# A change to a kernel

A Trainium2 kernel in raw Bass. Each change is traced through the code before it is run; then its result is given, and at the end why.

## The inputs

From the reference program:

~~~python
D_MODEL = 1024
BATCH = 1
SEQ = 1024
DEPTH = 2
DEC_BATCH = 8
DEC_SEQ = 8
PAST_LEN = 8192
PAGE_SIZE = 128
N_MIXERS = 2
N_POOL_LAYERS = (DEPTH + 1) // 2
N_GLA_LAYERS = DEPTH // 2
EXPAND = 2
D_INNER = EXPAND * D_MODEL
POOL_WINDOWS = (2, 4, 8, 16)
N_POOL_GROUPS = len(POOL_WINDOWS)
POOL_GROUP = D_INNER // N_POOL_GROUPS
POOL_BUF = max(POOL_WINDOWS) - 1
GLA_HEADS = 4
GLA_DK = D_MODEL // 2
GLA_DV = D_INNER
GLA_HK = GLA_DK // GLA_HEADS
GLA_HV = GLA_DV // GLA_HEADS
GLA_RANK = 16
GLA_GATE_NORM = 16.0
GLA_CHUNK = 32
GLA_IN = 2 * GLA_DK + 2 * GLA_DV + GLA_RANK
EPS = 1e-6
F32 = jnp.float32
kernel_name = 'hybrid_pool_gla_adaln_step'
_drawn_inputs = setup_inputs
def setup_inputs(seed: int = 0) -> dict:
    key = jax.random.key(seed)
    ks = jax.random.split(key, 20)
    nrm = lambda k, s, sc: jax.random.normal(k, s, F32) * sc
    return {
        'x_prompt': nrm(ks[0], (BATCH, SEQ, D_MODEL), 1.0),
        'x_sample': nrm(ks[1], (DEC_BATCH, DEC_SEQ, D_MODEL), 1.0),
        'c_prompt': nrm(ks[2], (BATCH, D_MODEL), 1.0),
        'c_sample': nrm(ks[3], (DEC_BATCH, D_MODEL), 1.0),
        'state_pool': nrm(ks[4], (N_POOL_LAYERS, DEC_BATCH, POOL_BUF, D_INNER), 1.0),
        'state_gla': nrm(ks[5], (N_GLA_LAYERS, DEC_BATCH, GLA_HEADS, GLA_HK, GLA_HV), 1.0),
        'ada_w': nrm(ks[6], (DEPTH, D_MODEL, 3 * D_MODEL), 0.5 * D_MODEL ** -0.5),
        'ada_b': nrm(ks[7], (DEPTH, 3 * D_MODEL), 0.02),
        'norm_g': 1.0 + nrm(ks[8], (DEPTH, D_MODEL), 0.02),
        'pool_w_in': nrm(ks[9], (N_POOL_LAYERS, D_MODEL, 2 * D_INNER), D_MODEL ** -0.5),
        'pool_w_grp': nrm(ks[10], (N_POOL_LAYERS, N_POOL_GROUPS, POOL_GROUP, POOL_GROUP), POOL_GROUP ** -0.5),
        'pool_scale': 1.0 + nrm(ks[11], (N_POOL_LAYERS, D_INNER), 0.02),
        'pool_w_out': nrm(ks[12], (N_POOL_LAYERS, D_INNER, D_MODEL), D_INNER ** -0.5),
        'gla_w_in': nrm(ks[13], (N_GLA_LAYERS, D_MODEL, GLA_IN), D_MODEL ** -0.5),
        'gla_w_gate_up': nrm(ks[14], (N_GLA_LAYERS, GLA_RANK, GLA_DK), GLA_RANK ** -0.5),
        'gla_b_gate': nrm(ks[15], (N_GLA_LAYERS, GLA_DK), 0.1),
        'gla_norm_g': 1.0 + nrm(ks[16], (N_GLA_LAYERS, GLA_DV), 0.02),
        'gla_w_out': nrm(ks[17], (N_GLA_LAYERS, GLA_DV, D_MODEL), GLA_DV ** -0.5),
        'final_g': 1.0 + nrm(ks[18], (D_MODEL,), 0.02),
    }
def setup_inputs(seed=0):
    import zlib
    import numpy as np
    out = dict(_drawn_inputs(seed))
    spreads = {}
    factors = {'pool_scale': 8.0, 'gla_norm_g': 8.0, 'final_g': 2.896}
    for name, (base, spread) in spreads.items():
        noise = np.random.default_rng([zlib.crc32(name.encode()), seed]).standard_normal(out[name].shape)
        drawn = base * np.exp(spread * noise) if base else spread * noise
        out[name] = __import__('jax').numpy.asarray(drawn.astype(out[name].dtype))
    for name, factor in factors.items():
        out[name] = (out[name] * factor).astype(out[name].dtype)
    return out
~~~

## The kernel

This version passes the check below. Parts that the changes do not touch are left out, as marked.

~~~python
import concourse.bass as bass
from concourse import mybir
from contextlib import ExitStack
P = 128
D = 1024
DI = 2048
KD = D // P
NG = 4
GW = DI // NG
KG = GW // P
TP = 1024
NB = 8
TS = 8
NS = NB * TS
T = TP + NS
# ... lines 16 to 22 left out
NSUP = TP // SUP
EPS = 1e-6
NC_ = 1 + NB
NT = [(0, 364), (364, 362), (726, 362)]
N2P = TP - NT[2][0]
# ... lines 28 to 40 left out
        self.unit, self.slot, self.names, self.after = {}, {}, [], []
        self.set, self.place, self.in_set = [], [], [0, 0]
# ... lines 43 to 53 left out
def trunk(nc, x_prompt, x_sample, c_prompt, c_sample, state_pool, state_gla, ada_w, ada_b, norm_g,
# ... lines 55 to 57 left out
    f32, f32r, i8 = mybir.dt.float32, mybir.dt.float32r, mybir.dt.int8
    ACT, ALU = mybir.ActivationFunctionType, mybir.AluOpType
    ds = bass.ds
    PP, GP = Plan(POOL_PLAN), Plan(GLA_PLAN)
    ctx = ExitStack()
    with ctx:
        def sb(name, shape, dt=f32, stack=ctx):
            return stack.enter_context(nc.sbuf_tensor(name, shape, dt))
# ... lines 66 to 79 stand in the diff
        oT = sb("oT", [P, KG, T])
        stage = sb("stage", [P, 2, 1024])
# ... lines 82 to 88 stand in the diff
        hist = sb("hist", [NB * BUF, 2, P], stack=early)
# ... lines 90 to 95 stand in the diff
        w_gl_hi = sb("w_gl_hi", [P, KD, RANK], f32r, stack=low_rank)
        w_gl_lo = sb("w_gl_lo", [P, KD, RANK], f32r, stack=low_rank)
        low_rank.close()
        S = sb("S", [P, GW])
        qd = sb("qd", [P, SUP])
        qs = sb("qs", [P, SUP])
# ... lines 102 to 109 stand in the diff
        start = ExitStack()
        ada0_parts = sb("ada0", [P, 4, KG * T], stack=start)
        ada0 = [ada0_parts[:, i, 0:KD * 512].rearrange("p (k n) -> p k n", k=KD) for i in (0, 2, 1, 3)]
        start.close()
        end = ExitStack()
        y_rows = sb("y_rows", [P, NSUP + 1, D], stack=end)
        g_rows = sb("g_rows", [P, D], stack=end)
        squares = sb("squares", [P, D], stack=end)
        y_sum = sb("y_sum", [P, NSUP + 1], stack=end)
        y_rms = sb("y_rms", [P, NSUP + 1], stack=end)
        end.close()
        h_hi = sb("h_hi", [P, KD, T], f32r)
        h_lo = sb("h_lo", [P, KD, T], f32r)
        heads = ExitStack()
        qT = sb("qT", [P, T], stack=heads)
        kT = sb("kT", [P, T], stack=heads)
        L = sb("L", [P, T], stack=heads)
        Kp = sb("Kp", [P, 4, SUP], stack=heads)
# ... lines 128 to 135 stand in the diff
        start.close()
        between = ExitStack()
        sq_all = sb("sq_all", [P, KD, T], stack=between)
        between.close()
        a_hi = sb("a_hi", [P, KG, T], f32r)
# ... lines 141 to 147 stand in the diff
        rms_diag = G[:, 0:T]
        rms_row = G[:, 0:T]
        sqx = [PQ[:, i * 364:(i + 1) * 364] for i in range(4)]
        ht = [PQ[:, (4 + i) * 364:(5 + i) * 364] for i in range(2)]
        hto = [PQ[:, 6 * 364:7 * 364], G[:, KD * NS:KD * NS + 364]]
        hs = G[:, 0:KD * NS].rearrange("p (k t) -> p k t", k=KD)
        xrow = [G[:, 0:D], PQ[:, 0:D], PQ[:, 1300:1300 + D], SZ[:, 0:D], stage[:, 0, :]] + \
               [oT[:, i, 0:D] for i in range(KG)]
        rstd = SZ
# ... lines 157 to 163 stand in the diff
        psX = ctx.enter_context(nc.psum_tensor("psX", [P, 2, 512], f32))
        X = [psX[:, i, :] for i in range(2)]
        ps_y = [psA[:, 0:2, :], psB[:, 0:2, :], psX[:, :, :]]
        def sem(name):
            return ctx.enter_context(nc.semaphore(name))
# ... lines 169 to 182 left out
        chain_v, chain_a, chain_p = sem("chain_v"), sem("chain_a"), sem("chain_p")
# ... lines 184 to 208 left out
        smp_att, smp_attr, smp_kT, ksm_ready = sem("smp_att"), sem("smp_attr"), sem("smp_kT"), sem("ksm_ready")
        s0_loaded = [sem(f"s0_loaded{i}") for i in range(4)]
        s0_stored = [sem(f"s0_stored{i}") for i in range(4)]
        s0_ready, smp_upd = sem("s0_ready"), sem("smp_upd")
        S_stored = sem("S_stored")
        smp_o_done, smp_o_evac, smp_ksT = sem("smp_o_done"), sem("smp_o_evac"), sem("smp_ksT")
# ... lines 215 to 227 left out
        def split_slot(lay, plan, eng, g, j):
# ... lines 229 to 231 left out
            nc.scalar.activation(w_hi[:, j % 2, :], stage[:, j % 2, :], ACT.Copy).then_inc(lay.hi_done, 1)
        def lo_slots(lay, plan, eng, g, j):
            eng.wait_ge(lay.hi_done, g * plan.slots + j + 1)
            nc.gpsimd.tensor_tensor(w_lo[:, j % 2, :], stage[:, j % 2, :], w_hi[:, j % 2, :].bitcast(f32),
                                    ALU.subtract).then_inc(lay.lo_done, 1)
# ... lines 237 to 279 left out
        def h_vector(dve, r, mod, before):
            def low(i):
# ... lines 282 to 284 left out
                nc.vector.scalar_tensor_tensor(
                    out=h_lo[:, k, n0:n0 + w], in0=ht[(i // 2) % 2][:, 0:w], scalar=mod[:, k, 0:1],
                    in1=h_hi[:, k, n0:n0 + w].bitcast(f32), op0=ALU.add, op1=ALU.subtract).then_inc(h_ready, 1)
            def scaled_x(i):
# ... lines 289 to 292 left out
                nc.vector.scalar_tensor_tensor(
                    out=(hto if k % 2 else ht)[(i // 2) % 2][:, 0:w], in0=xT[:, k, n0:n0 + w],
                    scalar=mod[:, 8 + k, 0:1], in1=rstd[:, n0:n0 + w], op0=ALU.mult, op1=ALU.mult).then_inc(ht_ready, 1)
            for i in range(0, 24, 2):
                if i in before:
                    before[i]()
                if i == 16:
# ... lines 300 to 304 left out
                    nc.vector.tensor_tensor(h4, x_s, r_s, ALU.mult).then_inc(hs_ready, 1)
                    dve.wait_ge(hs_ready, 3 * r + 1)
                    nc.vector.tensor_tensor(h4, h4, a_s, ALU.mult).then_inc(hs_ready, 1)
                    dve.wait_ge(hs_ready, 3 * r + 2)
                    nc.vector.tensor_tensor(h4, h4, sh_s, ALU.add).then_inc(hs_ready, 1)
# ... lines 310 to 315 left out
            nc.vector.tensor_tensor(h_lo[:, :, TP:T], hs, h_hi[:, :, TP:T].bitcast(f32),
                                    ALU.subtract).then_inc(h_ready, 1)
        def h_pool(pool, r):
            for i in range(1, 24, 2):
# ... lines 320 to 322 left out
                nc.gpsimd.tensor_tensor(h_lo[:, k, n0:n0 + w], hto[(i // 2) % 2][:, 0:w],
                                        h_hi[:, k, n0:n0 + w].bitcast(f32), ALU.subtract).then_inc(h_odd_ready, 1)
        def h_scalar(act, r, mod, before):
# ... lines 326 to 337 left out
            nc.scalar.activation(h_hi[:, :, TP:T], hs, ACT.Copy).then_inc(hshi_ready, 1)
        def mod_finish(dve, r, mod, k0, k1):
            g_b = vecT[:, V_NG + 8 * r + k0:V_NG + 8 * r + k1].unsqueeze(2).broadcast_to([P, k1 - k0, NC_])
            nc.vector.scalar_tensor_tensor(out=mod[:, 8 + k0:8 + k1, :], in0=mod[:, 8 + k0:8 + k1, :], scalar=1.0,
                                           in1=g_b, op0=ALU.add, op1=ALU.mult).then_inc(mod_ready, 1)
# ... lines 343 to 378 left out
        def add_branch(dve, lay, plan, g, name, mod, chain):
            for half in range(2):
# ... lines 381 to 384 left out
                nc.vector.tensor_tensor(gs_tmp[:].rearrange("p (b t) -> p b t", b=NB),
                                        src[:, 2, N2P:N2P + NS].rearrange("p (b t) -> p b t", b=NB),
                                        mod[:, 16 + m, 1:NC_].unsqueeze(2).broadcast_to([P, NB, TS]),
                                        ALU.mult).then_inc(chain_v, 1)
# ... lines 389 to 395 left out
                nc.vector.tensor_tensor(xT[:, m, TP:T], xT[:, m, TP:T], gs_tmp[:], ALU.add).then_inc(chain_v, 1)
                chain[0] += 1
                dve.wait_ge(chain_v, chain[0])
        def gate_tile(dve, lay, plan, g, i, chain):
            u = plan.unit[f"Z{i}"]
            dve.wait_ge(lay.evac[plan.set[u]], evacs(plan, g, u))
            nc.vector.tensor_tensor(oT[:, i, :], oT[:, i, :], SZ[:], ALU.mult).then_inc(chain_v, 1)
# ... lines 403 to 407 left out
            nc.vector.tensor_tensor(a_lo[:, i, :], oT[:, i, :], a_hi[:, i, :].bitcast(f32),
                                    ALU.subtract).then_inc(lay.act_ready, 1)
            dve.wait_ge(lay.act_ready, g * KG + i + 1)
        def add_head(dve, g, name, chain):
            for half in range(2):
# ... lines 413 to 416 left out
                nc.vector.tensor_tensor(row[:, TP:T].rearrange("p (b t) -> p b t", b=NB),
                                        src[:, 2, N2P:N2P + NS].rearrange("p (b t) -> p b t", b=NB),
                                        mods[1][:, 16 + m, 1:NC_].unsqueeze(2).broadcast_to([P, NB, TS]),
                                        ALU.mult).then_inc(chain_v, 1)
# ... lines 421 to 426 left out
                nc.vector.tensor_tensor(row[:, TP:T], row[:, TP:T], rms_row[:, TP:T], ALU.mult).then_inc(chain_v, 1)
                chain[0] += 1
                dve.wait_ge(chain_v, chain[0])
                nc.vector.tensor_tensor(xT[:, m, :], xT[:, m, :], row, ALU.add).then_inc(L1.evac[GP.set[u]], 1)
# ... lines 431 to 448 left out
        def _(sp):
            sp.dma_start(c_rows[0:1, :], c_prompt).then_inc(c_loaded, 16)
            sp.dma_start(c_rows[1:NC_, :], c_sample).then_inc(c_loaded, 16)
# ... lines 452 to 462 left out
            for i, q in enumerate((0, 2, 1, 3, 4, 5)):
                dst = ada0[i] if i < 4 else ada0_gate[:, i - 4, :, :]
                sp.dma_start(dst, ada_v[0][:, :, q * 512:(q + 1) * 512]).then_inc(ada0_loaded[i], 16)
            sp.dma_start(new_pool_sample[0, :, 0:BUF - TS, :], state_pool[0, :, TS:BUF, :]).then_inc(copied, 16)
            with sp.Fori(0, NG) as g:
                def load(j):
# ... lines 469 to 471 left out
                    dst = stage[:, j % 2, :]
                    if name[0] in "UZ":
                        src = w_in0[:, :, ds(g * GW + (DI if name[0] == "Z" else 0) + i * P, P)]
                        dst = dst.rearrange("p (k n) -> p k n", k=KD)
                    else:
                        src = (w_grp if name[0] == "G" else w_out0)[:, ds(g * KG, KG), i * P:(i + 2) * P]
                        dst = dst.rearrange("p (k n) -> p k n", k=KG)
                    sp.dma_start(dst, src).then_inc(L0.w_loaded[j % 2], 16)
# ... lines 480 to 482 left out
                def load_hist(i):
                    wait_apart(sp, hist_T, g * KG + i + 1)
                    sp.dma_start(hist[:, i % 2, :], hist_v[:, ds(g * GW + i * P, P)]).then_inc(hist_loaded[i % 2], 16)
# ... lines 486 to 501 left out
            with sp.Fori(0, NG) as g:
# ... lines 503 to 515 left out
                def load(j):
                    slot_free(L1, GP, g, j, sp)
                    name = GP.names[j]
                    dst = stage[:, j % 2, :]
                    if name[0] == "O":
                        i = int(name[1])
                        src = w_out1[:, ds(g * KG, KG), i * P:(i + 2) * P]
                        dst = dst.rearrange("p (k n) -> p k n", k=KG)
                    else:
# ... lines 525 to 528 left out
                        dst = dst.rearrange("p (k n) -> p k n", k=KD)
                    sp.dma_start(dst, src).then_inc(L1.w_loaded[j % 2], 16)
# ... lines 531 to 547 left out
            sp.wait_ge(L1.act_ready, KG * NG)
            sp.dma_start(g_rows[:], final_g.unsqueeze(0).broadcast_to([P, D])).then_inc(g_rows_loaded, 16)
            for i in range(4):
                sp.wait_ge(s0_stored[i], 16 * (1 + 2 * NG))
            sp.wait_ge(S_stored, 16 * (1 + NG))
            for s in range(NSUP + 1):
                n = P if s < NSUP else NS
                sp.wait_ge(y_evac, s + 1)
                dst = y_prompt[0, s * P:(s + 1) * P, :] if s < NSUP else y_sample.rearrange("b t n -> (b t) n")
                sp.dma_start(dst, y_rows[0:n, s, :]).then_inc(y_stored, 16)
# ... lines 558 to 560 left out
        def _(pool):
            n = 0
            def link(ins):
                nonlocal n
                n += 1
                ins.then_inc(chain_p, 1)
                pool.wait_ge(chain_p, n)
            link(pool.memset(ident[:], 0.0))
            link(pool.affine_select(out=ident[:], in_=ident[:], compare_op=ALU.not_equal, fill=1.0, base=0,
                                    pattern=[[-1, P]], channel_multiplier=1))
            link(pool.memset(ones[:], 1.0))
# ... lines 572 to 588 stand in the diff
            for g in range(NG):
                w = 2 << g
                link(pool.memset(win_inv[:, g:g + 1], 1.0 / w))
                link(pool.memset(cnt_inv[:, g, :], 1.0 / w))
                for t in range(w - 1):
                    link(pool.memset(cnt_inv[:, g, t:t + 1], 1.0 / (t + 1)))
            link(pool.memset(eps[:], EPS))
# ... lines 596 to 599 left out
            with pool.Fori(0, NG) as g:
                for j in range(PP.slots):
                    lo_slots(L0, PP, pool, g, j)
            n0, w = NT[2]
            pool.wait_ge(x_final, 1)
            for k in range(KD):
                pool.tensor_tensor(sq_all[:, k, n0:n0 + w], xT[:, k, n0:n0 + w], xT[:, k, n0:n0 + w],
                                   ALU.mult).then_inc(sq_last_ready, 1)
            pool.wait_ge(wgl_hi, 1)
            pool.tensor_tensor(w_gl_lo[:], w_gl[:], w_gl_hi[:].bitcast(f32), ALU.subtract).then_inc(wgl_lo, 1)
# ... lines 610 to 612 left out
            with pool.Fori(0, NG) as g:
# ... lines 614 to 623 left out
                def square_sum(s):
# ... lines 625 to 627 left out
                    pool.tensor_tensor(q[:, 0:2 * n], q[:, 0:2 * n], q[:, 2 * n:4 * n], ALU.add).then_inc(chain_p, 1)
                    pool.wait_ge(chain_p, s + 1)
                    pool.tensor_tensor(q[:, 0:n], q[:, 0:n], q[:, n:2 * n], ALU.add).then_inc(osum_ready, 1)
# ... lines 631 to 646 left out
        def _(act):
            act.wait_ge(cT_done, 1)
            nc.scalar.activation(csT[:].rearrange("p k c -> p (k c)"), X[0][:, 0:KD * NC_], ACT.Silu).then_inc(cs_ready, 1)
            act.wait_ge(vT_done, 1)
            nc.scalar.activation(vecT[:], X[1][:, 0:NVEC], ACT.Copy).then_inc(vec_ready, 1)
            for s in range(NSUP + 1):
                n = P if s < NSUP else NS
                act.wait_ge(xT_done, s + 1)
                nc.scalar.activation(xT[:, :, s * P:s * P + n],
                                     ps[s % 2][:, 0:2, :].rearrange("p a (k t) -> p (a k) t", k=4)[:, :, 0:n],
                                     ACT.Copy).then_inc(xT_ready, 1)
# ... lines 658 to 675 left out
            with act.Fori(0, NG) as g:
                def u_out(i):
# ... lines 678 to 682 left out
                    nc.scalar.activation(seg[:, :, 0:BUF], X[0][:, 0:NB * BUF].rearrange("p (b r) -> p b r", b=NB),
                                         ACT.Copy).then_inc(hist_evac, 1)
# ... lines 685 to 692 left out
                def ada_row(a, mini):
# ... lines 694 to 696 left out
                    nc.scalar.activation(mod_row[:], X[1][0:NC_, P:2 * P], ACT.Copy).then_inc(mini_free, 1)
# ... lines 698 to 701 left out
                def tail_store(i):
# ... lines 703 to 706 left out
                    nc.scalar.activation(tail_out[:, i % 2, :], X[1][0:NS + BUF, 0:P], ACT.Copy).then_inc(mini_free, 1)
# ... lines 708 to 730 left out
            for i in range(2):
                act.wait_ge(tail_stored[i], 32 + 64 * NG)
# ... lines 733 to 735 left out
            nc.scalar.activation(w_gl_hi[:], w_gl[:], ACT.Copy).then_inc(wgl_hi, 1)
            act.wait_ge(mod_ready, 3)
            h_scalar(act, 1, mods[1], {2: lambda: root(act, 1, 1), 10: lambda: root(act, 1, 2)})
            with act.Fori(0, NG) as g:
                def copy_out(name, dst, scale=1.0, wait=None):
                    u = GP.unit[name]
                    act.wait_ge(L1.unit_done, units(GP, g, u + 1))
                    if wait:
# ... lines 744 to 749 stand in the diff
                copy_out("Q", qT[:], scale=float(P) ** -0.5)
                split_slot(L1, GP, act, g, 2)
                copy_out("K", kT[:])
                split_slot(L1, GP, act, g, 3)
                u = GP.unit["LG"]
                act.wait_ge(L1.unit_done, units(GP, g, u + 1))
                for t, (n0, w) in enumerate(NT):
                    last = nc.scalar.activation(L[:, n0:n0 + w], ps[GP.set[u]][:, t, 0:w], ACT.Identity,
# ... lines 758 to 765 left out
                copy_out("V0", vT[0])
                split_slot(L1, GP, act, g, 4)
                copy_out("V1", vT[1])
# ... lines 769 to 775 left out
                nc.scalar.activation(dec[:, NSUP:NSUP + NB], L[:, TP + TS - 1:T:TS], ACT.Exp).then_inc(dec_ready, 1)
# ... lines 777 to 779 left out
                nc.scalar.activation(ks_s[:], ks_s[:], ACT.Exp).then_inc(smp_exp, 1)
# ... lines 781 to 800 left out
                def ksT_out(s):
# ... lines 802 to 804 left out
                    nc.scalar.activation(ksT[:, s % 2, :], ps[1][:, 1, 0:P], ACT.Copy).then_inc(ksT_ready, 1)
                def o_out(s):
                    if s < NSUP:
                        act.wait_ge(o_done, g * NSUP + s + 1)
                        src, c = ps[1][:, 0, :], slice(s * SUP, (s + 1) * SUP)
                    else:
                        act.wait_ge(smp_o_done, g + 1)
                        src, c = X[1][:, 256:512], slice(TP, T)
                    if s >= 2:
                        act.wait_ge(oms_done, g * (NSUP + 1) + s - 1)
                    nc.scalar.activation(sqo[s % 2][:, 0:src.shape[1]], src, ACT.Square).then_inc(osq_ready, 1)
                    nc.scalar.activation(oT[:, :, c], src.rearrange("p (e t) -> p e t", e=KG), ACT.Copy)\
                        .then_inc(o_evac if s < NSUP else smp_o_evac, 1)
                def gate_in(i):
# ... lines 819 to 822 left out
                    for t, (n0, w) in enumerate(NT):
                        last = nc.scalar.activation(szT[i][:, n0:n0 + w], ps[GP.set[u]][:, t, 0:w], ACT.Silu)
                    last.then_inc(L1.evac[GP.set[u]], 1)
                def high(i):
                    act.wait_ge(gated, g * KG + i + 1)
                    nc.scalar.activation(a_hi[:, i, :], oT[:, i, :], ACT.Copy).then_inc(gated_hi, 1)
# ... lines 829 to 835 stand in the diff
                    if s in (0, 4):
                        gate_in(s // 4)
                    if s + 1 < NSUP:
                        ksT_out(s + 1)
# ... lines 840 to 850 left out
                nc.scalar.activation(rms_cols[:, 0:NSUP], X[1][:, 0:NSUP], ACT.Sqrt, bias=eps[:, 0:1],
                                     scale=1.0 / GW)
                nc.scalar.activation(rms_cols[0:NS, NSUP:NSUP + 1], X[1][0:NS, NSUP:NSUP + 1], ACT.Sqrt,
                                     bias=eps[0:NS, 0:1], scale=1.0 / GW).then_inc(orms_ready, 1)
# ... lines 855 to 879 left out
        def _(dve):
            chain = [0]
            def link(ins):
                chain[0] += 1
                ins.then_inc(chain_v, 1)
                dve.wait_ge(chain_v, chain[0])
# ... lines 886 to 897 left out
            def shift_scale(part):
                dve.wait_ge(mod_done, part + 1)
# ... lines 900 to 902 left out
                dve.wait_ge(mod_ready, part + 1)
# ... lines 904 to 914 left out
            with dve.Fori(0, NG) as g:
                chain[0] = 0
                def pool_tile(i):
# ... lines 918 to 920 left out
                    src, dst, have = s1, s2, 1
                    for k in range(3):
# ... lines 923 to 928 left out
                        src, dst, have = dst, src, lo
# ... lines 930 to 939 left out
                    nc.vector.tensor_tensor(diff[:, 0:16], diff[:, 0:16], G[:, BUF:BUF + 16],
                                            ALU.subtract).then_inc(pooled, 1)
                    dve.wait_ge(pooled, g * KG + i + 2)
                    link(nc.vector.tensor_copy(a_hi[:, i, :], diff))
                    nc.vector.tensor_tensor(a_lo[:, i, :], diff, a_hi[:, i, :].bitcast(f32),
                                            ALU.subtract).then_inc(diff_ready, 1)
# ... lines 946 to 962 left out
            dve.wait_ge(mini_free, 1 + MINIS * NG)
# ... lines 964 to 973 left out
            link(nc.vector.memset(G[NS:P, TP:T], 0.0))
            link(nc.vector.memset(att_s[:], 0.0))
            link(nc.vector.memset(att[:], 0.0))
            chain_restart()
            with dve.Fori(0, NG) as g:
                chain[0] = 0
                dve.wait_ge(sp_ready, g + 1)
                link(nc.vector.scalar_tensor_tensor(out=L[:], in0=L[:], scalar=0.0, in1=SZ[:], op0=ALU.min,
                                                    op1=ALU.subtract))
                link(nc.vector.tensor_scalar(L[:], L[:], 1.0 / 16.0, None, ALU.mult))
                for s in range(NSUP):
                    c = slice(s * SUP, (s + 1) * SUP)
                    nc.vector.tensor_tensor_scan(L[:, c], ones[:, 0:SUP], L[:, c], 0.0, ALU.mult, ALU.add)
                for b in range(NB):
                    c = slice(TP + b * TS, TP + (b + 1) * TS)
                    last = nc.vector.tensor_tensor_scan(L[:, c], ones[:, 0:TS], L[:, c], 0.0, ALU.mult, ALU.add)
                last.then_inc(lg_ready, 1)
                def v_rows(i):
                    u = GP.unit[f"VT{i}"]
                    dve.wait_ge(L1.unit_done, units(GP, g, u + 1))
# ... lines 994 to 1000 stand in the diff
                    if s >= 1:
                        dve.wait_ge(att_done, g * NSUP + s)
                    nc.vector.tensor_copy(qd[:, 0:CH], L[:, c0:c0 + CH])
                    nc.vector.tensor_tensor(qd[:, CH:SUP].rearrange("p (b t) -> p b t", b=3),
                                            L[:, c0 + CH:c0 + SUP].rearrange("p (b t) -> p b t", b=3),
                                            L[:, c0 + CH - 1:c0 + SUP - 1:CH].unsqueeze(2).broadcast_to([P, 3, CH]),
                                            ALU.subtract).then_inc(qd_arg, 1)
                def scale_qk(s):
                    c = slice(s * SUP, (s + 1) * SUP)
                    dve.wait_ge(qd_exp, g * NSUP + s + 1)
                    nc.vector.tensor_tensor(qd[:], qd[:], qT[:, c], ALU.mult).then_inc(qd_ready, 1)
                    dve.wait_ge(ks_exp, g * NSUP + s + 1)
                    nc.vector.tensor_tensor(ks[:], ks[:], kT[:, c], ALU.mult).then_inc(ks_ready, 1)
                def scale_qs(s):
                    dve.wait_ge(qs_exp, g * NSUP + s + 1)
                    nc.vector.tensor_tensor(qs[:], qs[:], qT[:, s * SUP:(s + 1) * SUP], ALU.mult).then_inc(qs_ready, 1)
                def att_out(s):
# ... lines 1018 to 1020 left out
                    nc.vector.copy_predicated(att[:, s % 2, :], causal[:], X[0][:, 0:P])\
                        .then_inc(att_ready, 1)
                def state(s):
                    if s == 0:
                        dve.wait_ge(S_stored, g * 16 + 16)
                        dve.wait_ge(upd_done, g * NSUP + s + 1)
                        nc.vector.tensor_copy(S[:], ps[1][:, 2, :]).then_inc(S_ready, 1)
                    else:
                        dve.wait_ge(upd_done, g * NSUP + s + 1)
                        dve.wait_ge(S_ready, g * NSUP + s)
# ... lines 1031 to 1040 stand in the diff
                        out=v[:, b, :], in0=v[:, b, :], scalar=dec[:, NSUP + b:NSUP + b + 1], in1=ps[1][:, 2, :],
                        op0=ALU.mult, op1=ALU.add).then_inc(s0_ready, 1)
                def gate_product(i):
                    u = GP.unit[f"Z{i}"]
                    dve.wait_ge(L1.evac[0], evacs(GP, g, u))
                    nc.vector.scalar_tensor_tensor(out=oT[:, i, :], in0=oT[:, i, :],
                                                   scalar=vecT[:, ds(g * KG + (V_GN + i), 1)], in1=szT[i],
                                                   op0=ALU.mult, op1=ALU.mult).then_inc(gated, 1)
                def low(i):
# ... lines 1050 to 1056 left out
                    nc.vector.tensor_tensor(a_lo[:, i, :], oT[:, i, :], a_hi[:, i, :].bitcast(f32),
                                            ALU.subtract).then_inc(L1.act_ready, 1)
# ... lines 1059 to 1061 left out
                l_end = L[:, TP + TS - 1:T:TS].unsqueeze(2).broadcast_to([P, NB, TS])
                nc.vector.tensor_tensor(ks_s[:].rearrange("p (b t) -> p b t", b=NB), l_end,
                                        L[:, TP:T].rearrange("p (b t) -> p b t", b=NB), ALU.subtract).then_inc(smp_arg, 1)
# ... lines 1065 to 1067 left out
                nc.vector.tensor_tensor(qd_s[:], qd_s[:], qT[:, TP:T], ALU.mult)
                nc.vector.tensor_tensor(ki_s[:], ki_s[:], kT[:, TP:T], ALU.mult)
                nc.vector.tensor_tensor(ks_s[:], ks_s[:], kT[:, TP:T], ALU.mult).then_inc(smp_ready, 1)
                dve.wait_ge(dec_ready, g + 1)
# ... lines 1072 to 1078 stand in the diff
                scale_qk(1)
                for s in range(NSUP + 2):
                    if s >= 2:
                        ks_rows(s - 2)
# ... lines 1083 to 1105 left out
                nc.vector.tensor_scalar(rms_diag[0:NS, TP:T], ident[0:NS, 0:NS], rms_cols[0:NS, NSUP:NSUP + 1], None,
                                        ALU.mult).then_inc(odiag_ready, 1)
# ... lines 1108 to 1121 left out
            for s in range(NSUP + 1):
# ... lines 1123 to 1126 left out
                nc.vector.scalar_tensor_tensor(out=y_rows[0:n, s, :], in0=ps_y[s % 3][0:n].rearrange("p a n -> p (a n)"),
                                               scalar=y_rms[0:n, s:s + 1], in1=g_rows[0:n, :], op0=ALU.mult,
                                               op1=ALU.mult).then_inc(y_evac, 1)
        @block.tensor
        def _(pe):
# ... lines 1132 to 1138 left out
            nc.tensor.transpose(X[1][:, 0:NVEC], vec_rows, ident[0:NVEC, 0:NVEC]).then_inc(vT_done, 1)
# ... lines 1140 to 1182 left out
            with pe.Fori(0, NG) as g:
# ... lines 1184 to 1199 left out
                def tail_mini(i):
# ... lines 1201 to 1205 left out
                    nc.tensor.transpose(X[1][0:NS + BUF, 0:P], tail[:], ident[:]).then_inc(mini_done, 1)
# ... lines 1207 to 1228 left out
            for t, (n0, width) in enumerate(NT):
                pe.wait_ge(h_ready, 13 + (13 if t == 2 else 4 * (t + 1)))
                pe.wait_ge(h_odd_ready, 12 + 4 * (t + 1))
                for k in range(KD):
                    for pas, (w, a) in enumerate(((w_gl_hi, h_hi), (w_gl_hi, h_lo), (w_gl_lo, h_hi))):
                        last = nc.tensor.matmul(ps[0][0:RANK, t, 0:width], w[:, k, :], a[:, k, n0:n0 + width],
# ... lines 1235 to 1238 left out
            with pe.Fori(0, NG) as g:
                def v_transpose(i):
                    u = GP.unit[f"VT{i}"]
                    src = GP.unit[f"V{i}"]
# ... lines 1243 to 1251 stand in the diff
                    set_ready(pe, L1, GP, g, u)
                    pe.wait_ge(wup_loaded, g * 48 + 48)
                    for t, (n0, width) in enumerate(NT):
                        last = nc.tensor.matmul(ps[GP.set[u]][:, t, 0:width], w_up[32 * t:32 * t + RANK, :],
                                                glT[32 * t:32 * t + RANK, 0:width],
# ... lines 1257 to 1259 left out
                def fill(n):
# ... lines 1261 to 1270 left out
                def scores(s):
# ... lines 1272 to 1275 left out
                    else:
                        pe.wait_ge(smp_attr, g + 1)
# ... lines 1278 to 1281 left out
                def key_rows(s):
# ... lines 1283 to 1285 left out
                    else:
                        pe.wait_ge(smp_ksT, g + 1)
                    nc.tensor.transpose(ps[1][:, 1, 0:P], ks[:], ident[:]).then_inc(kT_done, 1)
                def output(s):
# ... lines 1290 to 1292 left out
                    for e in range(KG):
                        last = nc.tensor.matmul(ps[1][:, 0, e * P:(e + 1) * P], v[:, s, e * P:(e + 1) * P],
                                                att[:, s % 2, :], start=(e == 0), stop=(s == 0 and e == KG - 1),
                                                skip_group_check=True)
# ... lines 1297 to 1299 left out
                    if s:
                        for e in range(KG):
                            last = nc.tensor.matmul(ps[1][:, 0, e * P:(e + 1) * P], S[:, e * P:(e + 1) * P],
                                                    qs[:], start=False, stop=(e == KG - 1), skip_group_check=True)
                    last.then_inc(o_done, 1)
                def update(s):
                    pe.wait_ge(ksT_ready, g * NSUP + s + 1)
                    if s >= 3:
                        pe.wait_ge(s0_ready, g * NB + s - 2)
                    nc.tensor.matmul(ps[1][:, 2, :], ksT[:, s % 2, :], v[:, s, :], start=True,
                                     stop=True).then_inc(upd_done, 1)
# ... lines 1311 to 1323 stand in the diff
                        c = 256 + e * NS + b * TS
                        last = nc.tensor.matmul(X[1][:, c:c + TS], v[:, b, e * P:(e + 1) * P],
                                                qd_s[:, b * TS:(b + 1) * TS], start=False,
                                                stop=(b == NB - 1 and e == KG - 1), skip_group_check=True)
                    if b == NB - 1:
                        last.then_inc(smp_o_done, 1)
                    pe.wait_ge(ksm_ready, g * NB + b + 1)
                    if b + 2 < NSUP:
# ... lines 1332 to 1343 stand in the diff
                log_decay()
                project(pe, L1, GP, g, "V0")
                project(pe, L1, GP, g, "V1")
                v_transpose(0)
# ... lines 1348 to 1351 left out
                fill(3)
                v_transpose(3)
                fill(1)
                sample_scores()
                fill(1)
# ... lines 1357 to 1359 left out
                fill(FILL_START - 5)
                for s in range(NSUP + 2):
                    if s <= NSUP:
                        fill(1)
# ... lines 1364 to 1424 left out
~~~

## The check

Each version is built for the chip and then run in the instruction-level simulator with its race detector on. The run must end, and the outputs must be finite and agree with the reference within bounds. A version can fail by a data race, a semaphore race, a deadlock, NaN or inf, wrong values, a read of memory that it has not written, or a refusal by the build. The simulator fills memory that was never written with NaN and refuses most reads of bytes that still belong to an earlier tile.

## Change 1, to the kernel above

~~~diff
--- before.py
+++ after.py
@@ -66,14 +66,12 @@
         ident = sb("ident", [P, P])
         ones = sb("ones", [P, P])
         causal = sb("causal", [P, P], i8)
-        causal_s = sb("causal_s", [NS, NS], i8)
-        seq_rows = sb("seq_rows", [NS, NB])
+        causal_s = sb("causal_s", [P, NS], i8)
+        seq_two = sb("seq_two", [P, 2, NB])
+        seq_rows = sb("seq_rows", [P, NB])
         vecT = sb("vecT", [P, NVEC])
         csT = sb("csT", [P, KD, NC_])
-        mods = [sb("mod0", [P, 24, NC_]), sb("mod1", [P, 24, NC_])]
-        win_on = sb("win_on", [P, NG, 3])
-        win_inv = sb("win_inv", [P, NG])
-        cnt_inv = sb("cnt_inv", [P, NG, 16])
+        mod1 = sb("mod1", [P, 24, NC_])
         eps = sb("eps", [P, 1])
         gs_tmp = sb("gs_tmp", [P, NS])
         xT = sb("xT", [P, KD, T])
@@ -82,7 +80,7 @@
         w_hi = sb("w_hi", [P, 2, 1024], f32r)
         w_lo = sb("w_lo", [P, 2, 1024], f32r)
         G = sb("G", [P, WE + 1])
-        PQ = sb("PQ", [P, 2568])
+        PQ = sb("PQ", [P, 2 * (T + NS) + 364])
         SZ = sb("SZ", [P, T])
         early = ExitStack()
         ada_stage = sb("ada_stage", [P, KD, P], stack=early)
@@ -90,6 +88,10 @@
         tail_out = sb("tail_out", [NS + BUF, 2, P], stack=early)
         tail = sb("tail", [P, NS + BUF], stack=early)
         mod_row = sb("mod_row", [NC_, P], stack=early)
+        mods = [sb("mod0", [P, 24, NC_], stack=early), mod1]
+        win_on = sb("win_on", [P, NG, 3], stack=early)
+        win_inv = sb("win_inv", [P, NG], stack=early)
+        cnt_inv = sb("cnt_inv", [P, NG, 16], stack=early)
         early.close()
         low_rank = ExitStack()
         w_gl = sb("w_gl", [P, KD, RANK], stack=low_rank)
@@ -102,8 +104,9 @@
         ks = sb("ks", [P, SUP])
         ksT = sb("ksT", [P, 2, P])
         att = sb("att", [P, 2, SUP])
-        att_s = sb("att_s", [NS, NS])
-        ksm = sb("ksm", [NS, 2, P])
+        att_s = sb("att_s", [P, NS])
+        att_hl = sb("att_hl", [P, 2, NS], f32r)
+        ksm = sb("ksm", [P, 2, P], f32r)
         dec = sb("dec", [P, NSUP + NB])
         rms_cols = sb("rms_cols", [P, NSUP + 1])
         w_up = sb("w_up", [P, P])
@@ -128,8 +131,9 @@
         qd_s = sb("qd_s", [P, NS], stack=heads)
         ki_s = sb("ki_s", [P, NS], stack=heads)
         ks_s = sb("ks_s", [P, NS], stack=heads)
-        ksT_s = sb("ksT_s", [NS, P], stack=heads)
-        v = sb("v", [P, NSUP + 1, GW], stack=heads)
+        ksT_s = sb("ksT_s", [P, P], stack=heads)
+        v = sb("v", [P, NSUP, GW], stack=heads)
+        v_s = sb("v_s", [P, GW], f32r, stack=heads)
         heads.close()
         start = ExitStack()
         ada0_gate = sb("ada0_gate", [P, 2, KD, 512], stack=start)
@@ -141,7 +145,7 @@
         a_lo = sb("a_lo", [P, KG, T], f32r)
         s1 = PQ[:, 0:WE]
         s2 = PQ[:, 1300:1300 + WE]
-        vT = [PQ[:, 0:T], PQ[:, T:2 * T]]
+        vT = [PQ[:, 0:T + NS], PQ[:, T + NS:2 * (T + NS)]]
         szT = [PQ[:, 0:T], PQ[:, T:2 * T], SZ[:], PQ[:, 0:T]]
         scaled = [SZ[:], PQ[:, T:2 * T]]
         sqo = [G[:, i * GW:(i + 1) * GW] for i in range(2)]
@@ -157,7 +161,7 @@
         vec_rows = ada_stage[0:NVEC, 0, :]
         c_rows = stage[0:NC_, 1, :]
         mod_rows = oT[0:NC_].rearrange("p k t -> p (k t)")[:, 0:3 * D]
-        glT = PQ[:, 2 * T:2 * T + NT[0][1]]
+        glT = PQ[:, 2 * (T + NS):2 * (T + NS) + NT[0][1]]
         psA = ctx.enter_context(nc.psum_tensor("psA", [P, 3, 512], f32))
         psB = ctx.enter_context(nc.psum_tensor("psB", [P, 3, 512], f32))
         ps = [psA, psB]
@@ -572,17 +576,22 @@
             link(pool.memset(causal[:], 1))
             link(pool.affine_select(out=causal[:], in_=causal[:], compare_op=ALU.is_ge, fill=0, base=0,
                                     pattern=[[1, P]], channel_multiplier=-1))
-            link(pool.memset(seq_rows[:], 1.0))
-            link(pool.affine_select(out=seq_rows[:], in_=seq_rows[:], compare_op=ALU.is_ge, fill=0.0, base=0,
-                                    pattern=[[-TS, NB]], channel_multiplier=1))
-            link(pool.affine_select(out=seq_rows[:], in_=seq_rows[:], compare_op=ALU.is_ge, fill=0.0, base=TS - 1,
-                                    pattern=[[TS, NB]], channel_multiplier=-1))
-            cs3 = causal_s[:].rearrange("p (b t) -> p b t", b=NB)
-            link(pool.memset(causal_s[:], 1))
-            link(pool.affine_select(out=cs3, in_=cs3, compare_op=ALU.is_ge, fill=0, base=0,
-                                    pattern=[[-TS, NB], [0, TS]], channel_multiplier=1))
-            link(pool.affine_select(out=cs3, in_=cs3, compare_op=ALU.is_ge, fill=0, base=0,
-                                    pattern=[[TS, NB], [1, TS]], channel_multiplier=-1))
+            link(pool.memset(seq_two[:], 1.0))
+            link(pool.affine_select(out=seq_two[:], in_=seq_two[:], compare_op=ALU.is_ge, fill=0.0, base=0,
+                                    pattern=[[-NS, 2], [-TS, NB]], channel_multiplier=1))
+            link(pool.affine_select(out=seq_two[:], in_=seq_two[:], compare_op=ALU.is_ge, fill=0.0, base=TS - 1,
+                                    pattern=[[NS, 2], [TS, NB]], channel_multiplier=-1))
+            link(pool.tensor_tensor(seq_rows[:], seq_two[:, 0, :], seq_two[:, 1, :], ALU.add))
+            causal_two = mod1[:].rearrange("p m c -> p (m c)")[:, 0:2 * NS].rearrange("p (h c) -> p h c", h=2)
+            for h in range(2):
+                cs3 = causal_two[:, h, :].rearrange("p (b t) -> p b t", b=NB)
+                link(pool.memset(cs3, 1.0))
+                link(pool.affine_select(out=cs3, in_=cs3, compare_op=ALU.is_ge, fill=0.0, base=-NS * h,
+                                        pattern=[[-TS, NB], [0, TS]], channel_multiplier=1))
+                link(pool.affine_select(out=cs3, in_=cs3, compare_op=ALU.is_ge, fill=0.0, base=NS * h,
+                                        pattern=[[TS, NB], [1, TS]], channel_multiplier=-1))
+            link(pool.tensor_tensor(causal_two[:, 0, :], causal_two[:, 0, :], causal_two[:, 1, :], ALU.add))
+            link(pool.tensor_copy(causal_s[:], causal_two[:, 0, :]))
             link(pool.memset(win_on[:], 0.0))
             for k in range(3):
                 link(pool.memset(win_on[:, k + 1:NG, k:k + 1], 1.0))
@@ -744,6 +753,8 @@
                         wait()
                     for t, (n0, w) in enumerate(NT):
                         last = nc.scalar.activation(dst[:, n0:n0 + w], ps[GP.set[u]][:, t, 0:w], ACT.Copy, scale=scale)
+                    if name[0] == "V":
+                        last = nc.scalar.activation(dst[:, T:T + NS], ps[GP.set[u]][:, 2, N2P:N2P + NS], ACT.Copy)
                     last.then_inc(L1.evac[GP.set[u]], 1)
                 split_slot(L1, GP, act, g, 0)
                 split_slot(L1, GP, act, g, 1)
@@ -829,7 +840,7 @@
                 exps(0)
                 exp_qs(0)
                 act.wait_ge(smp_kT, g + 1)
-                nc.scalar.activation(ksT_s[:], ps[1][0:NS, 1, 0:P], ACT.Copy).then_inc(smp_ksT, 1)
+                nc.scalar.activation(ksT_s[:], ps[1][:, 1, 0:P], ACT.Copy).then_inc(smp_ksT, 1)
                 ksT_out(0)
                 exps(1)
                 for s in range(NSUP):
@@ -994,7 +1005,9 @@
                     for half in range(2):
                         nc.vector.tensor_copy(v[:, 4 * half:4 * half + 4, i * P:(i + 1) * P],
                                               ps[1][:, half, :].rearrange("p (s n) -> p s n", s=4))
-                    nc.vector.tensor_copy(v[0:NS, NSUP, i * P:(i + 1) * P], ps[1][0:NS, 2, 0:P])\
+                    link(nc.vector.tensor_copy(v_s[:, i * P:(i + 1) * P], ps[1][:, 2, 0:P]))
+                    nc.vector.tensor_tensor(v_s[NS:P, i * P:(i + 1) * P], ps[1][NS:P, 2, 0:P],
+                                            v_s[NS:P, i * P:(i + 1) * P].bitcast(f32), ALU.subtract)\
                         .then_inc(L1.evac[1], 1)
                 def qd_args(s):
                     c0 = s * SUP
@@ -1031,10 +1044,12 @@
                         nc.vector.scalar_tensor_tensor(out=S[:], in0=S[:], scalar=dec[:, s:s + 1], in1=ps[1][:, 2, :],
                                                        op0=ALU.mult, op1=ALU.add).then_inc(S_ready, 1)
                 def ks_rows(b):
-                    if b >= 2:
-                        dve.wait_ge(smp_upd, g * NB + b - 1)
-                    nc.vector.tensor_scalar(ksm[:, b % 2, :], ksT_s[:], seq_rows[:, b:b + 1], None,
-                                            ALU.mult).then_inc(ksm_ready, 1)
+                    if b >= 1:
+                        dve.wait_ge(smp_upd, g * NB + b)
+                    link(nc.vector.tensor_scalar(ksm[:, 0, :], ksT_s[:], seq_rows[:, b:b + 1], None, ALU.mult))
+                    nc.vector.scalar_tensor_tensor(out=ksm[:, 1, :], in0=ksT_s[:], scalar=seq_rows[:, b:b + 1],
+                                                   in1=ksm[:, 0, :].bitcast(f32), op0=ALU.mult,
+                                                   op1=ALU.subtract).then_inc(ksm_ready, 1)
                 def sample_state(b):
                     dve.wait_ge(smp_upd, g * NB + b + 1)
                     nc.vector.scalar_tensor_tensor(
@@ -1072,7 +1087,10 @@
                 scale_qk(0)
                 scale_qs(0)
                 wait_apart(dve, smp_att, g + 1)
-                nc.vector.copy_predicated(att_s[:], causal_s[:], X[0][0:NS, 0:NS]).then_inc(smp_attr, 1)
+                link(nc.vector.copy_predicated(att_s[:], causal_s[:], X[0][:, 0:NS]))
+                link(nc.vector.tensor_copy(att_hl[:, 0, :], att_s[:]))
+                nc.vector.tensor_tensor(att_hl[:, 1, :], att_s[:], att_hl[:, 0, :].bitcast(f32),
+                                        ALU.subtract).then_inc(smp_attr, 1)
                 att_out(0)
                 dve.wait_ge(smp_ksT, g + 1)
                 qd_args(1)
@@ -1243,9 +1261,8 @@
                     set_ready(pe, L1, GP, g, u)
                     pe.wait_ge(L1.evac[GP.set[src]], evacs(GP, g, src))
                     for s in range(NSUP + 1):
-                        n = P if s < NSUP else NS
-                        last = nc.tensor.transpose(ps[GP.set[u]][0:n, s // 4, (s % 4) * P:(s % 4 + 1) * P],
-                                                   vT[i % 2][:, s * P:s * P + n], ident[:])
+                        last = nc.tensor.transpose(ps[GP.set[u]][:, s // 4, (s % 4) * P:(s % 4 + 1) * P],
+                                                   vT[i % 2][:, s * P:(s + 1) * P], ident[:])
                     last.then_inc(L1.unit_done, 1)
                 def log_decay():
                     u = GP.unit["LG"]
@@ -1311,13 +1328,19 @@
                 def sample_scores():
                     set_ready(pe, L1, GP, g, GP.unit["ATT"])
                     pe.wait_ge(smp_ready, g + 1)
-                    nc.tensor.matmul(X[0][0:NS, 0:NS], ki_s[:], qd_s[:], start=True, stop=True).then_inc(smp_att, 1)
-                    nc.tensor.transpose(ps[1][0:NS, 1, 0:P], ks_s[:], ident[:]).then_inc(smp_kT, 1)
+                    for half in (slice(0, NS), slice(NS, P)):
+                        last = nc.tensor.matmul(X[0][half, 0:NS], ki_s[:], qd_s[:], start=True, stop=True)
+                    last.then_inc(smp_att, 1)
+                    for half in (slice(0, NS), slice(NS, P)):
+                        last = nc.tensor.matmul(ps[1][half, 1, 0:P], ks_s[:], ident[:], start=True, stop=True)
+                    last.then_inc(smp_kT, 1)
                 def sample_intra():
                     pe.wait_ge(smp_attr, g + 1)
                     for e in range(KG):
-                        nc.tensor.matmul(X[1][:, 256 + e * NS:256 + (e + 1) * NS], v[0:NS, NSUP, e * P:(e + 1) * P],
-                                         att_s[:], start=(e == 0), stop=False, skip_group_check=True)
+                        for part in range(2):
+                            nc.tensor.matmul(X[1][:, 256 + e * NS:256 + (e + 1) * NS], v_s[:, e * P:(e + 1) * P],
+                                             att_hl[:, part, :], start=(e == 0 and part == 0), stop=False,
+                                             skip_group_check=True)
                 def sample(b):
                     pe.wait_ge(s0_loaded[b % 4], g * 32 + (b // 4) * 16 + 16)
                     for e in range(KG):
@@ -1332,12 +1355,12 @@
                         pe.wait_ge(S_ready, g * NSUP + b + 3)
                     else:
                         pe.wait_ge(s0_ready, g * NB + b)
-                    nc.tensor.matmul(ps[1][:, 2, :], ksm[:, b % 2, :], v[0:NS, NSUP, :], start=True,
+                    nc.tensor.matmul(ps[1][:, 2, :], ksm[:, 0, :], v_s[:], start=True, stop=False)
+                    nc.tensor.matmul(ps[1][:, 2, :], ksm[:, 1, :], v_s[:], start=False,
                                      stop=True).then_inc(smp_upd, 1)
                 def mean_square(s):
-                    n = P if s < NSUP else NS
                     pe.wait_ge(osum_ready, g * (NSUP + 1) + s + 1)
-                    nc.tensor.matmul(X[1][0:n, s:s + 1], sqo[s % 2][:, 0:n], ones[:, 0:1], start=False,
+                    nc.tensor.matmul(X[1][:, s:s + 1], sqo[s % 2][:, 0:P], ones[:, 0:1], start=False,
                                      stop=True, skip_group_check=True).then_inc(oms_done, 1)
                 for name in ("Q", "K"):
                     project(pe, L1, GP, g, name)
~~~

### Trace

1. Hunks in order.
   - H1: `causal_s`, `seq_rows` grow to P rows; `seq_two` added; `mod0`, `win_on`, `win_inv`, `cnt_inv` leave the permanent tiles.
   - H2: PQ 2568 → 2668 columns.
   - H3: those four tiles re-enter on the `early` stack.
   - H4: `att_s`, `ksm` on P rows; new `att_hl`, f32r.
   - H5: `ksT_s` on P rows; `v` loses a block; new `v_s`.
   - H6, H7: `vT` becomes 1152 columns each; `glT` moves to 2304.
   - H8: mask building on Pool, scratch in `mod1`.
   - H9: an extra ACT copy of the sample columns for V.
   - H10, H11: full-row `ksT_s` copy; split `v_s`.
   - H12, H13: `ksm` hi/lo with a tighter wait; `att_hl` hi/lo.
   - H14 to H16: PE transposes on full blocks, two-half scores, paired matmuls, `mean_square` on 128 rows.

2. Masks (H8). For h=0 the selects keep p-8b >= 0 and 8b+t-p >= 0. For h=1 the bases -64 and +64 keep the same rule for p-64. The two images cover disjoint rows, so the add gives 0 or 1, and the copy to i8 is exact. The scratch is 128 of `mod1`'s 216 columns. `seq_two` uses step -64 on its first dimension, the same pattern; b=7 keeps rows 56..63 and 120..127. The real `mod1` values come later; their writing lines are left out. Values close correctly.

3. PQ (H2, H6, H7). `vT[0]` is 0..1152, `vT[1]` 1152..2304, `glT` 2304..2668: exact fit. `vT[0]` now overlaps `scaled[1]` and `szT[1]` at 1088..1152. Can V0 of group g+1 overwrite a row that `add_head` of group g still reads? Q and K go before V0. If they occupy the two PSUM sets, their `set_ready` covers the last O evacuations, and `add_head` increments `evac` on the instruction that reads `row` last. The body of `set_ready` is left out, so this is only likely.

4. Hi/lo algebra. `vT[:, T:T+64]` repeats the samples, so the last transpose gives 128 rows of v. `v_s` rows 64..127 become v - hi(v), after a `link` that waits for the hi copy. Both start at partition 64 in out and in1, and one input is PSUM. `att_hl` holds hi and lo of scores duplicated in both halves, so the contraction over 128 rows is (v_hi+v_lo) times att_hi, plus the same times att_lo. That is the full product.

5. `ksm` now uses both slots for one b. `ks_rows(b)` for b=1 waits `smp_upd` >= g*8+1, the end of update 0, whose second matmul carries the increment. For b=7 it waits g*8+7. Does PE need `ksm_ready` for b before DVE has seen `smp_upd` for b-1? PE update b-1 precedes its own wait for b, and its other waits in `sample` are `s0_loaded` and `S_ready` or `s0_ready`. The printed schedule gives `ks_rows(s - 2)` first in a trip; the rest of the trip is left out. No cycle shows.

6. `mean_square(8)` reads `sqo[0][:, 0:128]`. The Square wrote 256 columns; Pool's first add wrote 0..127, its second 0..63. All are written; output rows 64..127 of column 8 are not used by `rms_cols[0:NS, NSUP:NSUP + 1]`. The score halves write rows 0..63 and 64..127, whole quadrants, so one half's clearing leaves the other's alone.

7. Stacks (H1, H3, H4). `early.close()` returns the space, and the tiles after it reuse the same addresses. Does everything allocated before first GLA use still lie beyond `early`? Bytes per partition of `early`, from its base: `ada_stage` 8·128·4 = 4096; `hist` 1024 → 5120; `tail_out` 1024 → 6144; `tail` (64+15)·4 = 316 → 6460; `mod_row` 512 → 6972; `mod0` 24·9·4 = 864 → 7836; `win_on` 48 → 7884; `win_inv` 16 → 7900; `cnt_inv` 4·16·4 = 256 → 8156.

8. The permanent tiles from the same base (`low_rank` is closed before S): S 2048; `qd`, `qs`, `ks` 512 each → 3584; `ksT` 1024 → 4608; `att` 1024 → 5632; `att_s` 256 → 5888; `att_hl` 512 → 6400; `ksm` 1024 → 7424; `dec` 64 → 7488; `rms_cols` 36 → 7524; `w_up` 512 → 8036. Before the change this chain ended at 7524 and `early` at 6972, so 552 bytes stood clear. Now `early` ends 120 bytes past the chain.

9. The next allocation is `ada0_parts = sb("ada0", ..., stack=start)`, at 8036; after `start.close()` and `end.close()`, `h_hi` sits at 8036 too. Both overlap `cnt_inv` at 8036..8156, which are elements 34..63: the tail of group 2 and all of group 3. Does padding rescue it? With 32-byte padding, `early` ends at 8192 and the chain at 8064: 128 bytes overlap. With 64 they end at 8256 and 8064. The overlap survives.

10. Who touches these bytes? Pool runs `link(pool.memset(cnt_inv[:, g, :], 1.0 / w))` for g=2 and 3; from the block's start to there only `chain_p` waits are printed, none on SP or PE. SP runs `sp.dma_start(dst, ada_v[0][...])` with i=0 into `ada0[0]`, which is `ada0_parts[:, 0, 0:4096]`, bytes 8036 upward on all partitions. The SP lines just before are left out (452 to 462). Nothing printed orders the DMA against the Pool memset. The big-picture page of the Trainium skill says that engines have their own streams and synchronize only through semaphores. Two unordered writes to one place result.

11. Could an unseen wait save it? If SP waited for Pool's constants, the DMA would overwrite `cnt_inv` with `ada_w`, and `h_hi[:, 0, 0:30]` would overwrite it again before the pool tiles use it for group 3. So an order would not turn the race into a pass.

12. Also `w_up` (7524..8036) now lies over `mod0`, `win_on`, `win_inv` and part of `cnt_inv`, and is filled by an SP DMA whose waits are left out. It may run while `add_branch` still reads `mod0`. This is possible rather than certain.

13. Weighing: the hi/lo arithmetic and masks hold, but the `early` stack now outgrows the tiles meant to cover it. The first meeting is at kernel start, Pool's `cnt_inv` memset against the SP load of `ada0[0]`, with no printed order. The forecast is a data race, and no pass behind it if some hidden wait orders the two.

Verdict before the run: it fails with a data race (chance of passing: 5 in 100).

### Result

The version failed with a data race.

~~~text
RaceCondition: Single-core race (core 0)
WRITE(cnt_inv) without proper synchronization with prior op WRITE(ada0) that updates ada0_loaded0 to 16, but this WRITE only waited on ada0_loaded0 >= 0. The prior op is SDMA packets on HWDGE queue of SP (qSPDynamicHW) engines 0,1,2,3,4,5,6,7,8,9,10,11,12,13,14,15 (#17 on engine 0).
Prior Instruction I-69 :  SP DMACopy out=[dt.float32@ada0_set:[[17408, 128], [512, 8], [1, 512]]] in=[dt.float32@in_ada_w_set:[[3072, 128], [393216, 8], [1, 512]]] queue=qSPDynamicHW mode=Copy oob_is_err=True cce_op=AluOpType.bypass single_packet=False ant_dge_precooked=True  update:S[ada0_loaded0]+=16
Current Instruction I-662 :  PL Memset wait:S[chain_p]>=30 out=[dt.float32@cnt_inv_set+32:[[64, 128], [1, 16]]] mode=Const constant=1040187392  update:S[chain_p]++1
~~~

## Trying a fix

Steps 9 and 10 found this: I-69 is SP's `ada0[0]` load, and I-662 is Pool's group 2 memset of `cnt_inv` (+32, constant 0.125), which had waited only on `ada0_loaded0 >= 0`. Step 12's `w_up` over `mod0` may be the same slip and is moved too.

~~~diff
--- before.py
+++ after.py
@@ -92,5 +92,5 @@
         win_on = sb("win_on", [P, NG, 3], stack=early)
         win_inv = sb("win_inv", [P, NG], stack=early)
-        cnt_inv = sb("cnt_inv", [P, NG, 16], stack=early)
+        cnt_inv = PQ[:, 2 * (T + NS) + 300:2 * (T + NS) + 364].rearrange("p (g t) -> p g t", g=NG)
         early.close()
         low_rank = ExitStack()
@@ -100,4 +100,5 @@
         low_rank.close()
         S = sb("S", [P, GW])
+        w_up = sb("w_up", [P, P])
         qd = sb("qd", [P, SUP])
         qs = sb("qs", [P, SUP])
@@ -110,5 +111,4 @@
         dec = sb("dec", [P, NSUP + NB])
         rms_cols = sb("rms_cols", [P, NSUP + 1])
-        w_up = sb("w_up", [P, P])
         start = ExitStack()
         ada0_parts = sb("ada0", [P, 4, KG * T], stack=start)
~~~

`early` ends at 7900, below 8036, and no tile grows. `cnt_inv` takes PQ columns 2604 to 2667, past the old 2568, which only `glT` reaches, after the pool layer. `w_up` moves to 2048..2560, over `ada_stage` and clear of `w_gl`. The new risk is its load racing with the last `ada_stage` reads; SP's left-out `w_gl` load likely already waits for them. A pass is likelier than not. Chance of passing: 72 in 100.

The patched version passed the check.

The run confirms that moving `cnt_inv` into the tail of PQ cures the race on its bytes; the patched version was not run on a chip. The change gives up nothing it set out to do. Calling `w_up` over `mod0` "the same slip" guesses at left-out SP lines, and no run tested that move alone. A permanent `cnt_inv`, as before the change, is another place, for 256 bytes per partition, if SBUF still has them.

## Why change 1 failed

The rule is on the big-picture page of the Trainium skill: engines synchronize only through semaphores. Before the change `cnt_inv` had permanent bytes that no later tile reused, so Pool's memsets and SP's load needed no order.

A chip would be harmed: the late memset damages `ada_w` values or the load destroys the factors 1/w and 1/(t+1) in `cnt_inv`, and `h_hi` later covers the same bytes.

The trace in hindsight. The forecast before the first run was right. Steps 7 to 10 decided it, and they hold.

Step 9 left padding open. The message narrows it: 64-byte padding would overlap from element 16, so the group 1 memset would have been reported first. No padding or 32 bytes fits group 2.

Step 10 rested on left-out SP lines; the message settles that nothing ordered the pair. Step 3 rested on an unseen `set_ready`, and the patched version, which keeps that overlap, passes. Step 12 called `w_up` over `mod0` possible rather than certain. The first message says nothing of it and the patched version moves `w_up`, so neither run shows that it was a fault.

To carry over. When a tile moves into a stack that is closed and reused, add up the bytes of the stack and of the tiles allocated over it. Then check each overlap for an order that puts every use of one tile before the first write of the other, by semaphores where two engines take part, DMA loads at kernel start included.
